# A change to a kernel

A Trainium2 kernel in Tile for eight cores. Each change is traced through the code before it is run; then its result is given, and at the end why.

## The inputs

From the reference program:

~~~python
D_MODEL = 1024
BATCH = 1
SEQ = 512
DEPTH = 1
HEAD_DIM = 64
A_Q_HEADS = 6
A_KV_HEADS = 2
A_GROUPS = A_Q_HEADS // A_KV_HEADS
B_Q_HEADS = 6
B_KV_HEADS = 2
B_GROUPS = B_Q_HEADS // B_KV_HEADS
M_HEADS = 4
N_MEM = 256
GRID_W = 64
Q_BLOCK = 128
WINDOW = 128
ROPE_THETA = 10000.0
N_BRANCHES = 3
N_EXPERTS = 32
TOP_K = 4
D_EXPERT = D_MODEL
SWIGLU_ALPHA = 1.702
SWIGLU_LIMIT = 7.0
MOE_BLOCK = 128
EPS = 1e-6
A_Q = A_Q_HEADS * HEAD_DIM
A_KV = A_KV_HEADS * HEAD_DIM
B_Q = B_Q_HEADS * HEAD_DIM
B_KV = B_KV_HEADS * HEAD_DIM
M_Q = M_HEADS * HEAD_DIM
GATE_W = N_BRANCHES * D_MODEL
IN_WIDTH = A_Q + 2 * A_KV + B_Q + 2 * B_KV + M_Q + GATE_W
kernel_name = "hybrid_gated_gqa_window_memory_moe_encoder"
_drawn_inputs = setup_float32
def setup_float32(seed: int = 0) -> dict:
    key = jax.random.key(0)
    ks = jax.random.split(key, 24)
    f32 = jnp.float32
    w = lambda k, shape, fan_in: jax.random.normal(k, shape, f32) * fan_in ** -0.5
    gain = lambda k, shape: 1.0 + 0.02 * jax.random.normal(k, shape, f32)
    small = lambda k, shape, sc: sc * jax.random.normal(k, shape, f32)
    L = DEPTH
    return {
        "x": jax.random.normal(ks[0], (BATCH, SEQ, D_MODEL), f32),
        "mem": jax.random.normal(ks[1], (BATCH, N_MEM, D_MODEL), f32),
        "norm_mix": gain(ks[2], (L, D_MODEL)),
        "w_in": w(ks[3], (L, D_MODEL, IN_WIDTH), D_MODEL),
        "q_norm_a": gain(ks[4], (L, HEAD_DIM)),
        "k_norm_a": gain(ks[5], (L, HEAD_DIM)),
        "sink_b": small(ks[6], (L, B_Q_HEADS), 0.5),
        "norm_mem": gain(ks[7], (L, D_MODEL)),
        "w_mem_kv": w(ks[8], (L, D_MODEL, 2 * M_Q), D_MODEL),
        "w_branch_a": w(ks[9], (L, A_Q, D_MODEL), A_Q),
        "w_branch_b": w(ks[10], (L, B_Q, D_MODEL), B_Q),
        "w_branch_m": w(ks[11], (L, M_Q, D_MODEL), M_Q),
        "w_out": w(ks[12], (L, D_MODEL, D_MODEL), D_MODEL),
        "norm_ffn": gain(ks[13], (L, D_MODEL)),
        "w_router": w(ks[14], (L, D_MODEL, N_EXPERTS), D_MODEL),
        "b_router": small(ks[15], (L, N_EXPERTS), 0.01),
        "w_gate_up": w(ks[16], (L, N_EXPERTS, D_MODEL, 2 * D_EXPERT), D_MODEL),
        "b_gate_up": small(ks[17], (L, N_EXPERTS, 2 * D_EXPERT), 0.02),
        "w_down": w(ks[18], (L, N_EXPERTS, D_EXPERT, D_MODEL), D_EXPERT),
        "b_down": small(ks[19], (L, N_EXPERTS, D_MODEL), 0.02),
        "norm_final": gain(ks[20], (D_MODEL,)),
    }
def setup_float32(seed=0):
    import zlib
    import numpy as np
    out = dict(_drawn_inputs(seed))
    spreads = {}
    factors = {'norm_mix': 3.018,
     'q_norm_a': 6.422,
     'k_norm_a': 7.023,
     'sink_b': 61.576,
     'norm_mem': 5.471,
     'b_gate_up': 18.361,
     'b_down': 21.312,
     'norm_final': 8.678,
     'norm_ffn': 4.428,
     'b_router': 6.634}
    for name, (base, spread) in spreads.items():
        noise = np.random.default_rng([zlib.crc32(name.encode()), seed]).standard_normal(out[name].shape)
        drawn = base * np.exp(spread * noise) if base else spread * noise
        out[name] = __import__('jax').numpy.asarray(drawn.astype(out[name].dtype))
    for name, factor in factors.items():
        out[name] = (out[name] * factor).astype(out[name].dtype)
    return out
def setup_inputs():
    return {k: jnp.asarray(v).astype(jnp.bfloat16) for k, v in setup_float32(0).items()}
~~~

## The kernel

This version passes the check below. Parts that the changes do not touch are left out, as marked.

~~~python
import numpy as np
import ml_dtypes
import concourse.bass as bass
from concourse import mybir
BF = mybir.dt.bfloat16
H16 = mybir.dt.float16
F32 = mybir.dt.float32
AF = mybir.ActivationFunctionType
OP = mybir.AluOpType
AX = mybir.AxisListType
GROUPS = [list(range(8))]
EPS = 1e-6
C = 104
def input_shard_spec():
    c8 = ("core_a", "core_b", "hbm")
    return {
        "x": (None, c8, None),
        "w_gate_up": (None, c8, None, None),
        "b_gate_up": (None, c8, None),
        "w_down": (None, c8, None, None),
        "b_down": (None, c8, None),
    }
def _tables():
    s = np.arange(512)
    rows, cols = s // 64, s % 64
    def tab(pos, d):
        inv = np.float32(10000.0) ** (-np.arange(0, d, 2, dtype=np.float32) / np.float32(d))
        ang = pos.astype(np.float32)[:, None] * inv[None, :].astype(np.float32)
        c, sn = np.cos(ang), np.sin(ang)
        return np.concatenate([c, c], 1), np.concatenate([-sn, sn], 1)
    ca1, sa1 = tab(rows, 32)
    ca2, sa2 = tab(cols, 32)
# ... lines 33 to 39 left out
    p = np.arange(128)
    ident = np.eye(128, dtype=np.float32)
    sel = np.zeros((128, 3, 6), np.float32)
    hi = p // 64
# ... lines 44 to 49 left out
    iota = np.tile(np.arange(128, dtype=np.float32), (128, 1))
    e2 = ((p[:, None] % 64) == (p[None, :] % 64)).astype(np.float32)
    h1 = np.concatenate([ident, e2], 1).astype(np.float16)
    h2 = np.concatenate([tri, iota, sel.reshape(128, 18)], 1).astype(np.float16)
    return rope, win, h1, h2
def kernel(tc, ins, outs):
    nc = tc.nc
# ... lines 57 to 65 left out
    def order(b, a, sync=False):
        cls = mybir.DependencyClass.Sync if sync else mybir.DependencyClass.NoSync
        raw = lambda v: v if isinstance(v, mybir.Instruction) else v.ins
        tc.add_manual_dep(raw(b), raw(a).name,
                          mybir.DependencyInfo(cls, mybir.DependencyReason.DATA), reason="order")
    def last_ins():
        return nc.cur_bb.bb.instructions[-1]
    bulk_log = []
    DEPTH = 4
    def bulk(out, in_, free=False):
        ins_ = nc.sync.dma_start(out=out, in_=in_)
        if not free and len(bulk_log) >= DEPTH:
            order(ins_, bulk_log[-DEPTH], sync=True)
        bulk_log.append(ins_)
        return ins_
    with tc.sbuf_pool(name="wp", bufs=10) as wp, tc.sbuf_pool(name="cst", bufs=1) as cp, \
            tc.psum_pool(name="ps", bufs=8) as pp:
        ta_cm = tc.sbuf_pool(name="ta", bufs=1)
        tp = ta_cm.__enter__()
        ap = tp
        def bank(shape, dt=F32):
            return pp.tile(shape, dt, name="bk", tag="bk")
        def wtile():
            return wp.tile([128, 4096], BF, name="w", tag="w")
        warm = cp.tile([128, 1], F32, name="warm")
        nc.vector.memset(warm[:], 0.0)
        x2 = cp.tile([128, 512], BF, name="x2")
        nc.sync.dma_start(out=x2[0:64, :], in_=x[:, 0:512])
        nc.scalar.dma_start(out=x2[64:128, :], in_=x[:, 512:1024])
        h1 = cp.tile([128, 256], H16, name="h1")
        nc.sync.dma_start(out=h1[:], in_=h1_d[:, :])
        ident, e2 = h1[:, 0:128], h1[:, 128:256]
        gmix = ap.tile([128, 512], BF, name="gmix")
        for h in range(2):
            nc.scalar.dma_start(out=gmix[h * 64:(h + 1) * 64, :],
                                in_=ins["norm_mix"][0][h * 512:(h + 1) * 512].unsqueeze(0).broadcast_to([64, 512]))
        wkv_t = wtile()
        wkv = wkv_t[:].rearrange("p (k c) -> p k c", k=8)
        for k4 in range(2):
# ... lines 105 to 108 left out
        rp = ap.tile([128, 128], F32, name="rp")
        nc.sync.dma_start(out=rp[:], in_=rope_d[bass.ds(pid_sp, 1)].rearrange("a p f -> (a p) f"))
        gq = ap.tile([128, 2, 64], BF, name="gq")
        nc.gpsimd.dma_start(out=gq[0:64, 0, :], in_=ins["q_norm_a"][0].unsqueeze(0).broadcast_to([64, 64]))
        nc.gpsimd.dma_start(out=gq[0:64, 1, :], in_=ins["k_norm_a"][0].unsqueeze(0).broadcast_to([64, 64]))
        h2c = cp.tile([128, 274], H16, name="h2c")
        nc.sync.dma_start(out=h2c[:], in_=h2_d[:, :])
        tri, iota, sel = h2c[:, 0:128], h2c[:, 128:256], h2c[:, 256:274]
        wq_t = [wtile() for _ in range(2)]
        wq = [t[:].rearrange("p (k c) -> p k c", k=4) for t in wq_t]
        for (t, a, b) in ((0, 0, 4), (1, 0, 2), (1, 2, 4)):
# ... lines 120 to 123 left out
        win = ap.tile([128, 512], BF, name="win")
# ... lines 125 to 127 left out
        grow = ap.tile([16, 128], BF, name="grow")
        nc.sync.dma_start(out=grow[0:8, :], in_=ins["norm_mem"][0].rearrange("(k p) -> k p", p=128))
        nc.sync.dma_start(out=grow[8:16, :], in_=ins["norm_ffn"][0].rearrange("(k p) -> k p", p=128))
        snk = ap.tile([128, 6], BF, name="snk")
        nc.sync.dma_start(out=snk[:], in_=ins["sink_b"][0].unsqueeze(0).broadcast_to([128, 6]))
        mem = ap.tile([128, 2, 1024], BF, name="mem", tag="m4", bufs=2)
        nc.sync.dma_start(out=mem[:], in_=ins["mem"][0].rearrange("(c p) d -> p c d", p=128))
        wms = ap.tile([128, 8, 64], BF, name="wms")
        nc.sync.dma_start(out=wms[:], in_=ins["w_mem_kv"][0][:, bass.ds(pid_sp * 64, 64)].rearrange("(k p) c -> p k c", p=128))
        wg_t = wtile()
        wg = wg_t[:, 0:3072].rearrange("p (k c) -> p k c", k=8)
        for j in range(2):
            bulk(wg[:, j * 4:j * 4 + 4, :], w_in[j * 512:(j + 1) * 512, bass.ds(pid_sp * 384 + 1536, 384)]
                 .rearrange("(k p) c -> p k c", p=128))
        wb = [wtile() for _ in range(2)]
        wb4 = [t[:].rearrange("p (i n) -> p i n", i=4) for t in wb]
        bulk(wb4[0][:, 3, :], ins["w_branch_m"][0][0:128, :])
# ... lines 145 to 150 left out
        wr = ap.tile([128, 8, 32], BF, name="wr")
        nc.sync.dma_start(out=wr[:], in_=ins["w_router"][0].rearrange("(k p) c -> p k c", p=128))
        wo = [wtile() for _ in range(2)]
        for j in range(4):
            bulk(wo[j // 2][:, (j % 2) * 2048:(j % 2 + 1) * 2048].rearrange("p (k c) -> p k c", k=2),
                 ins["w_out"][0][j * 256:(j + 1) * 256, :].rearrange("(k p) c -> p k c", p=128))
        gffn = cp.tile([128, 512], BF, name="gffn")
        gfin = cp.tile([128, 512], BF, name="gfin")
        for t, v in ((gffn, ins["norm_ffn"][0]), (gfin, ins["norm_final"])):
            for h in range(2):
                nc.sync.dma_start(out=t[h * 64:(h + 1) * 64, :],
                                  in_=v[h * 512:(h + 1) * 512].unsqueeze(0).broadcast_to([64, 512]))
        br = cp.tile([128, 32], BF, name="br")
        nc.sync.dma_start(out=br[:], in_=ins["b_router"][0].unsqueeze(0).broadcast_to([128, 32]))
        bgr = cp.tile([64, 128], BF, name="bgr")
        nc.sync.dma_start(out=bgr[:], in_=ins["b_gate_up"][0].rearrange("e (c f) -> (e c) f", f=128))
        ys = cp.tile([128, 4, 1024], H16, name="ys", tag="big8", bufs=4)
        nc.gpsimd.dma_start(out=ys[C:C + 1].rearrange("p e c -> p (e c)"),
                            in_=ins["b_down"][0].rearrange("(o e) c -> o (e c)", o=1))
        def load_gu(e, q):
            t = wtile()
            src = ins["w_gate_up"][0, e].rearrange("(k p) c -> p k c", p=128)
            for hh in range(4):
                bulk(t[:, hh * 1024:(hh + 1) * 1024].rearrange("p (k c) -> p k c", k=2),
                     src[:, hh * 2:(hh + 1) * 2, q * 512:(q + 1) * 512])
            return t[:].rearrange("p (k c) -> p k c", k=8)
        def load_dn(e, q):
            t = wtile()
            src = ins["w_down"][0, e].rearrange("(k p) c -> p k c", p=128)
            for hh in range(4):
                bulk(t[:, hh * 1024:(hh + 1) * 1024].rearrange("p (k c) -> p k c", k=1),
                     src[:, q * 4 + hh:q * 4 + hh + 1, :])
            return t[:].rearrange("p (k c) -> p k c", k=4)
        hT_all = cp.tile([128, 8, 512], H16, name="hT_all", tag="big8", bufs=4)
        h2a = cp.tile([128, 8, 512], H16, name="h2a", tag="big8", bufs=4)
        kv = ap.tile([128, 8, 256], H16, name="kv")
        gT = ap.tile([128, 8, 192], H16, name="gT")
        Ga = cp.tile([128, 8, 32], H16, name="Ga")
        kmv = ap.tile([128, 8, 128], H16, name="kmv")
        cc_cm = tc.collective(replica_groups=GROUPS, shared_outs=[kv[:], hT_all[:], gT[:], h2a[:], Ga[:], kmv[:]], sems=6)
        cc = cc_cm.__enter__()
        sent = []
        def exchange(i, dst, src, **how):
            cc.remote_dma_broadcast_einops(dst, src, remote_sem=cc.sems[i], **how)
            sent.append(last_ins())
            cc.wait_inc(cc.sems[i], 16, acquire=[dst])
        ET = mybir.EngineType
        ms_cm = tc.manual_schedule(engines={ET.PE, ET.Activation, ET.DVE, ET.Pool})
        ms_cm.__enter__()
        zz = cp.tile([128, 128], BF, name="zz")
# ... lines 201 to 203 left out
        def keep_warm(n, src):
            bw = bank([128, 4, 128])
            for _ in range(n):
                nc.tensor.matmul(bw[:], src[:, 0:128], src[:, 0:128].unsqueeze(1).broadcast_to([128, 4, 128]), start=True, stop=True)
        mhalf = cp.tile([128, 1], F32, name="mhalf")
        nc.vector.memset(mhalf[:], -0.5)
        expo = cp.tile([128, 1], F32, name="expo")
        nc.vector.memset(expo[0:64], -0.5)
        nc.vector.memset(expo[64:128], 0.0)
        m2 = cp.tile([128, 128], F32, name="m2")
        nc.vector.tensor_scalar(out=m2[:], in0=e2, scalar1=1.0 / 1024, scalar2=None, op0=OP.mult)
        identb = ap.tile([128, 128], BF, name="identb")
        nc.vector.tensor_copy(identb[:], ident)
        ones = cp.tile([128, 128], H16, name="ones")
        nc.gpsimd.memset(ones[:], 1.0)
        ident32 = cp.tile([128, 128], F32, name="ident32")
        nc.gpsimd.tensor_copy(ident32[:], ident)
        gsw = ap.tile([128, 2, 64], BF, name="gsw")
        nc.gpsimd.memset(gsw[64:128], 1.0)
        gv, gw = (t[0:64].rearrange("p s (a b c) -> p (s a) b c", a=2, b=2) for t in (gq, gsw))
        for b in range(2):
            nc.gpsimd.tensor_copy(gw[:, :, b, :], gv[:, :, 1 - b, :])
        ct = ap.tile([128, 2, 64], F32, name="ct")
        st = ap.tile([128, 2, 64], F32, name="st")
        def rstd_half(src, name, warm_n=0):
            junk = tp.tile([128, 512], BF, name="junk", tag="junk")
            ss = tp.tile([128, 1], F32, name="ss_" + name)
            nc.scalar.activation(junk[:], src, AF.Square, accum_out=ss[:])
            pm = bank([128, 1])
            nc.tensor.matmul(pm[:], m2[:], ss[:], start=True, stop=True)
            r = tp.tile([128, 1], F32, name="r_" + name)
            nc.vector.tensor_scalar(out=ss[:], in0=pm[:], scalar1=EPS, scalar2=None, op0=OP.add)
            nc.gpsimd.tensor_tensor(out=r[:], in0=ss[:], in1=mhalf[:], op=OP.pow)
            return r
        keep_warm(8, zz[:])
        r1 = rstd_half(x2[:], "x")
        keep_warm(5, zz[:])
        h16 = tp.tile([128, 512], H16, name="h16")
        nc.vector.scalar_tensor_tensor(out=h16[:], in0=x2[:], scalar=r1[:], in1=gmix[:], op0=OP.mult, op1=OP.mult)
        nc.gpsimd.tensor_tensor(out=ct[:], in0=rp[:, 0:64].unsqueeze(1).broadcast_to([128, 2, 64]), in1=gq[:], op=OP.mult)
        nc.gpsimd.tensor_tensor(out=st[:], in0=rp[:, 64:128].unsqueeze(1).broadcast_to([128, 2, 64]), in1=gsw[:], op=OP.mult)
        ph = bank([128, 4, 128], H16)
        for c in range(4):
            nc.tensor.transpose(ph[:, c, :], h16[:, c * 128:(c + 1) * 128], ident)
        hT = ap.tile([128, 8, 64], H16, name="hT")
        nc.vector.tensor_copy(hT[:].rearrange("p (h c) t -> p c h t", h=2), ph[:].rearrange("p c (h t) -> p c h t", h=2))
        def swapped(ap2, heads, a):
            return ap2.rearrange("p (h b c) -> p h b c", h=heads * a, b=2)
        def rope_parts(pz, pzs, nh, gi, name):
            def scratch(nm):
                if nh == 6:
                    return tp.tile([128, 512], F32, name=nm + name, tag="scr2", bufs=4)[:, 0:384].rearrange("p (h d) -> p h d", h=6)
                return tp.tile([128, nh, 64], F32, name=nm + name)[:]
            sq, t1, t2 = scratch("sq"), scratch("t1"), scratch("t2")
            bc = lambda t: t[:, gi, :].unsqueeze(1).broadcast_to([128, nh, 64])
            hd = lambda p: p.rearrange("p (h d) -> p h d", d=64)
            nc.scalar.activation(sq.rearrange("p h d -> p (h d)"), pz, AF.Square, scale=0.125)
            nc.vector.tensor_tensor(out=t2, in0=hd(pzs), in1=bc(st), op=OP.mult)
            return sq, t1, t2, lambda: nc.vector.tensor_tensor(out=t1, in0=hd(pz), in1=bc(ct), op=OP.mult)
        bkv = bank([128, 512])
        bks = bank([128, 128])
        for k in range(8):
            l = hT[:, k, :]
            for b in range(2):
                o = slice(b * 64, b * 64 + 64)
                nc.tensor.matmul(bkv[o, 0:256], l, wkv[:, k, b * 256:(b + 1) * 256], start=(k == 0), stop=(k == 7))
            for s in range(2):
                for b in range(2):
                    o = slice(b * 64, b * 64 + 64)
                    ov = swapped(bks[o, :], 2, 2 - b)
                    wv = swapped(wkv[:, k, b * 256:b * 256 + 128], 2, 2 - b)
                    nc.tensor.matmul(ov[:, :, s, :], l, wv[:, :, 1 - s, :], start=(k == 0 and s == 0),
                                     stop=(k == 7 and s == 1), skip_group_check=True)
        pay = ap.tile([128, 256], H16, name="pay")
        k16 = tp.tile([128, 2, 64], H16, name="k16")
        sqk, t1k, t2k, mul1k = rope_parts(bkv[:, 0:128], bks[:], 2, 1, "k")
        nc.scalar.copy(pay[:, 128:256], bkv[:, 128:256])
        ssk = tp.tile([128, 2], F32, name="ssk")
        nc.vector.tensor_reduce(out=ssk[:], in_=sqk, axis=AX.X, op=OP.add)
        nc.vector.tensor_scalar(out=ssk[:], in0=ssk[:], scalar1=EPS, scalar2=None, op0=OP.add)
        fack = tp.tile([128, 2], F32, name="fack")
        nc.gpsimd.tensor_tensor(out=fack[:], in0=ssk[:], in1=expo[:].broadcast_to([128, 2]), op=OP.pow)
        mul1k()
        nc.vector.tensor_tensor(out=t1k, in0=t1k, in1=t2k, op=OP.add)
        nc.vector.tensor_tensor(out=k16[:], in0=t1k, in1=fack[:].unsqueeze(2).broadcast_to([128, 2, 64]), op=OP.mult)
        bq = bank([128, 512])
        bqs = bank([128, 384])
# ... lines 291 to 310 left out
        g16 = tp.tile([16, 128], H16, name="g16")
        pgt_ = bank([128, 16], H16)
        gcol = tp.tile([128, 16], F32, name="gcol")
# ... lines 314 to 320 left out
        q16 = tp.tile([128, 6, 64], H16, name="q16")
# ... lines 322 to 325 left out
        qm16 = tp.tile([128, 128], H16, name="qm16")
        nc.scalar.copy(qm16[:], bq[:, 384:512])
        ssq = tp.tile([64, 6], F32, name="ssq")
        nc.vector.tensor_reduce(out=ssq[:], in_=sqq[0:64], axis=AX.X, op=OP.add)
        nc.vector.tensor_scalar(out=ssq[:], in0=ssq[:], scalar1=EPS, scalar2=None, op0=OP.add)
        fq = tp.tile([64, 6], F32, name="fq")
# ... lines 332 to 337 left out
        qT = tp.tile([128, 2, 192], H16, name="qT")
        nc.vector.tensor_copy(qT[:].rearrange("p b (i t) -> p i b t", i=3), pq[:, 0:3].rearrange("p i (b t) -> p i b t", b=2))
        qmT = tp.tile([128, 128], H16, name="qmT")
        nc.scalar.copy(qmT[:], pq[:, 3])
        memT = tp.tile([128, 8, 256], BF, name="memT", tag="m4", bufs=2)
        ms = tp.tile([128, 2], F32, name="ms")
# ... lines 344 to 356 left out
        fs6 = tp.tile([128, 3, 6], F32, name="fs6")
        nc.vector.scalar_tensor_tensor(out=fs6[:], in0=pf[:].unsqueeze(1).broadcast_to([128, 3, 6]), scalar=128.0,
                                       in1=sel.rearrange("p (a b) -> p a b", a=3), op0=OP.mult, op1=OP.mult)
        fs = tp.tile([128, 3], F32, name="fs")
# ... lines 361 to 364 left out
        wmg = tp.tile([128, 8, 64], H16, name="wmg")
        snk3 = cp.tile([128, 3], F32, name="snk3")
        tsel = tp.tile([128, 3, 6], F32, name="tsel")
# ... lines 368 to 393 left out
        def sm_a(key, ps_s, ncol, sink, fac=None):
            m = tp.tile([128, 1], F32, name="m", tag="m", bufs=6)
            nc.vector.tensor_reduce(out=m[:], in_=ps_s, axis=AX.X, op=OP.max)
            nb = tp.tile([128, 1], F32, name="nb", tag="nb", bufs=6)
            sm = tp.tile([128, 1], F32, name="sm", tag="sm", bufs=6)
            P = tp.tile([128, ncol], H16, name="P", tag="P%d" % ncol, bufs=3 if ncol == 512 else 2)
# ... lines 400 to 408 left out
            if sink is not None:
                es = tp.tile([128, 1], F32, name="es", tag="es", bufs=3)
                nc.scalar.activation(es[:], sink, AF.Exp, bias=nb[:])
            sc[key] = (P, sm, es)
        def sm_b(key, ncol):
            P, sm, es = sc[key]
            if es is not None:
                nc.vector.tensor_tensor(out=sm[:], in0=sm[:], in1=es[:], op=OP.add)
            rc = tp.tile([128, 1], F32, name="rc", tag="rc", bufs=4)
            nc.vector.reciprocal(rc[:], sm[:])
            Pn = tp.tile([128, ncol], H16, name="Pn", tag="Pn%d" % ncol, bufs=3 if ncol == 512 else 2)
            nc.vector.tensor_scalar(out=Pn[:], in0=P[:], scalar1=rc[:], scalar2=None, op0=OP.mult)
            sc[key] = Pn
        oT = tp.tile([128, 8, 64], H16, name="oT")
        PT = [tp.tile([128, 8, 128], H16, name="PT%d" % T, tag="scr2", bufs=4) for T in range(3)]
        def pt_tile(T):
            pt = bank([128, 8, 128], H16)
            for R in range(8):
                for bi in range(2):
                    nc.tensor.transpose(pt[bi * 64:(bi + 1) * 64, R, :], sc["P", T, bi][:, R * 64:(R + 1) * 64], ident)
            return pt
        def pt_copy(T, pt):
            nc.vector.tensor_copy(PT[T][:, 0:4, :], pt[:, 0:4, :])
            nc.scalar.copy(PT[T][:, 4:8, :], pt[:, 4:8, :])
        gs = ap.tile([128, 8, 192], H16, name="gs")
        def gates(i):
            pz = bank([128, 8, 64])
            for k in range(8):
                nc.tensor.matmul(pz[:], wg[:, k, i * 128:(i + 1) * 128], hT_all[:, :, k * 64:(k + 1) * 64],
                                 start=(k == 0), stop=(k == 7))
            return pz
        def gates_act(i, pz):
            nc.scalar.activation(gs[:, :, i * 64:(i + 1) * 64], pz[:], AF.Tanh, scale=0.5)
        def A_(T, bi):
            sm_a(("P", T, bi), sc[T, bi][:], 512, snk3[:, T:T + 1] if bi == 1 else None, fs[:, T:T + 1] if bi == 0 else None)
        def B_(T, bi):
            sm_b(("P", T, bi), 512)
# ... lines 446 to 449 left out
        mr = tp.tile([128, 2], F32, name="mr")
# ... lines 451 to 466 left out
        pay2 = ap.tile([128, 2, 64], H16, name="pay2")
# ... lines 468 to 486 left out
        kmT = tp.tile([128, 2, 256], H16, name="kmT")
# ... lines 488 to 508 left out
        def pv_one(T, osl, qsl, g):
            og = slice(g * 64, g * 64 + 64)
            for R in range(8):
                for bi in range(2):
                    kr = slice(bi * 64, bi * 64 + 64)
                    nc.tensor.matmul(po[bi][og, osl], kv[kr, R, 128 + g * 64:128 + (g + 1) * 64], PT[T][kr, R, qsl],
                                     start=(R == 0), stop=(R == 7))
        pv_one(0, slice(0, 128), slice(0, 128), 0)
        pv_one(1, slice(0, 128), slice(0, 128), 1)
        for g in range(2):
            pv_one(2, slice(128, 192), slice(g * 64, g * 64 + 64), g)
        ptm = bank([128, 4, 128], H16)
        for j in range(2):
            for c in range(2):
                nc.tensor.transpose(ptm[:, j * 2 + c, :], sc["P", "m", j][:, c * 128:(c + 1) * 128], ident)
        for bi in range(2):
            eng = (nc.vector.tensor_copy, nc.scalar.copy)[bi]
            eng(oT[:, 3 * bi:3 * bi + 3, :], po[bi][:].rearrange("p (i t) -> p i t", i=3))
        PTm = tp.tile([128, 4, 128], H16, name="PTm")
        nc.vector.tensor_copy(PTm[:], ptm[:])
        mT = tp.tile([128, 8, 64], H16, name="mT")
        mm_ = [tp.tile([128, 8, 64], H16, name="mm%d" % b) for b in range(3)]
        pbr = [bank([128, 8, 64]) for _ in range(3)]
        def branch(b, ks):
            for R in range(8):
                for i, k in enumerate(ks):
                    nc.tensor.matmul(pbr[b][:, R, :], wbr[k][:, R * 128:(R + 1) * 128], oT[:, k, :],
                                     start=(i == 0), stop=(i == len(ks) - 1))
        def gate_mul(b, Rs):
            nc.vector.scalar_tensor_tensor(out=mm_[b][:, Rs], in0=g24[:, b * 8 + Rs.start:b * 8 + Rs.stop, :], scalar=1.0,
                                           in1=pbr[b][:, Rs], op0=OP.add, op1=OP.mult)
        branch(0, (0, 1, 2))
        gate_mul(0, slice(0, 8))
        pom = bank([128, 2, 64])
        for j in range(2):
            for c in range(2):
                for hp in range(2):
                    r = slice(hp * 64, hp * 64 + 64)
                    nc.tensor.matmul(pom[r, j, :], kmv[:, 4 + 2 * j + hp, c * 64:(c + 1) * 64],
                                     PTm[:, j * 2 + c, hp * 64:(hp + 1) * 64], start=(c == 0), stop=(c == 1))
        nc.scalar.copy(oT[:, 6:8, :], pom[:])
        branch(1, (3, 4, 5))
        gate_mul(1, slice(0, 8))
        branch(2, (6, 7))
        nc.vector.tensor_tensor(out=mm_[0][:], in0=mm_[0][:], in1=mm_[1][:], op=OP.add)
        keep_warm(6, zz[:])
        pxo = bank([128, 512])
        for hh in range(2):
            Rs = slice(hh * 4, hh * 4 + 4)
            gate_mul(2, Rs)
            nc.vector.tensor_tensor(out=mT[:, Rs], in0=mm_[0][:, Rs], in1=mm_[2][:, Rs], op=OP.add)
            for R in range(hh * 4, hh * 4 + 4):
                for h in range(2):
                    nc.tensor.matmul(pxo[h * 64:(h + 1) * 64, :], mT[:, R, :],
                                     wo[R // 4][:, (R % 4) * 1024 + h * 512:(R % 4) * 1024 + (h + 1) * 512],
                                     start=(R == 0), stop=(R == 7))
        xn = cp.tile([128, 512], F32, name="xn")
        nc.vector.scalar_tensor_tensor(out=xn[:], in0=pxo[:], scalar=0.5, in1=x2[:], op0=OP.mult, op1=OP.add)
        wr32 = ap.tile([128, 8, 32], F32, name="wr32")
        nc.gpsimd.tensor_tensor(out=wr32[:], in0=wr[:], in1=gcol[:, 8:16].unsqueeze(2).broadcast_to([128, 8, 32]), op=OP.mult)
        bgT = cp.tile([128, 64], F32, name="bgT")
        bgf = tp.tile([64, 128], H16, name="bgf")
        nc.gpsimd.tensor_copy(bgf[:], bgr[:])
        p2 = bank([128, 4, 128])
        for c in range(4):
            nc.tensor.transpose(p2[:, c, :], xn[:, c * 128:(c + 1) * 128], ident32[:])
        r2 = rstd_half(xn[:], "x2")
        xnT = tp.tile([128, 4, 128], F32, name="xnT", tag="scr2", bufs=4)
        nc.scalar.copy(xnT[:, 0:2], p2[:, 0:2])
        nc.vector.tensor_copy(xnT[:, 2:4], p2[:, 2:4])
        h2s = ap.tile([128, 512], H16, name="h2s")
# ... lines 580 to 585 left out
        lg = tp.tile([128, 32], F32, name="lg")
        nc.vector.scalar_tensor_tensor(out=lg[:], in0=pl[:], scalar=r2[:], in1=br[:], op0=OP.mult, op1=OP.add)
        v8 = tp.tile([128, 8], F32, name="v8")
        nc.vector.max(out=v8[:], in_=lg[:])
        nv = tp.tile([128, 1], F32, name="nv")
        nc.vector.tensor_scalar(out=nv[:], in0=v8[:, 0:1], scalar1=-1.0, scalar2=None, op0=OP.mult)
        ex = tp.tile([128, 32], F32, name="ex")
        nc.scalar.activation(ex[:], lg[:], AF.Exp, bias=nv[:])
        gsum = tp.tile([128, 1], F32, name="gsum")
        eg = tp.tile([128, 32], F32, name="eg")
        nc.vector.scalar_tensor_tensor(out=eg[:], in0=lg[:], scalar=v8[:, 3:4], in1=ex[:], op0=OP.is_ge, op1=OP.mult,
                                       accum_out=gsum[:])
        rg = tp.tile([128, 1], F32, name="rg")
        nc.vector.reciprocal(rg[:], gsum[:])
        G = ap.tile([128, 32], H16, name="G")
# ... lines 601 to 604 left out
        psb = bank([128, 64], H16)
        nc.tensor.transpose(psb[:], bgf[:], ident[0:64, 0:64])
        nc.scalar.copy(bgT[:], psb[:])
        keep_warm(14, h2s[:])
        ms_cm.__exit__(None, None, None)
        ta_cm.__exit__(None, None, None)
        tm_cm = tc.sbuf_pool(name="tm", bufs=1, reuse_waits="tile")
        tp = tm_cm.__enter__()
        Gl = cp.tile([128, 8, 4], H16, name="Gl")
        nc.vector.tensor_copy(Gl[:], Ga[:, :, bass.ds(pid_dve * 4, 4)])
        mk = cp.tile([128, 8, 4], H16, name="mk")
        nc.vector.tensor_scalar(out=mk[:], in0=Gl[:], scalar1=0.0, scalar2=None, op0=OP.is_gt)
        pp_ = bank([128, 8, 4])
        nc.tensor.matmul(pp_[:], tri[0:64, :], mk[0:64], start=True, stop=False, skip_group_check=True)
        for R in range(7):
            nc.tensor.matmul(pp_[:, R + 1:8, :], ones[0:64, :], mk[0:64, R:R + 1, :].broadcast_to([64, 7 - R, 4]),
                             start=False, stop=(R == 6), skip_group_check=True)
        pen = tp.tile([128, 8, 4], F32, name="pen")
        nc.vector.tensor_scalar(out=pen[:], in0=mk[:], scalar1=-4096.0, scalar2=4096.0, op0=OP.mult, op1=OP.add)
        pos = cp.tile([128, 8, 4], F32, name="pos")
        nc.vector.tensor_tensor(out=pos[:], in0=pp_[:], in1=pen[:], op=OP.add)
        ST = cp.tile([128, 4, 512], H16, name="ST")
        Ss, Sgs = [None] * 4, [None] * 4
        def select(e):
            S = tp.tile([128, 8, C], H16, name="S", tag="S", bufs=2)
            for hh in range(2 if e == 0 else 1):
                Rs = slice(hh * 4, hh * 4 + 4) if e == 0 else slice(0, 8)
                n = Rs.stop - Rs.start
                nc.vector.tensor_tensor(out=S[:, Rs], in0=iota[:, 0:C].unsqueeze(1).broadcast_to([128, n, C]),
                                        in1=pos[:, Rs, e:e + 1].broadcast_to([128, n, C]), op=OP.is_equal)
            Sg = tp.tile([64, 8, C + 2], H16, name="Sg", tag="Sg", bufs=2)
            nc.gpsimd.tensor_tensor(out=Sg[:, :, 0:C], in0=S[0:64], in1=Gl[0:64, :, e:e + 1].broadcast_to([64, 8, C]), op=OP.mult)
            nc.gpsimd.tensor_copy(Sg[:, :, C:C + 1], Gl[0:64, :, e:e + 1])
            Ss[e], Sgs[e] = S, Sg
        def gather(e):
            S = Ss[e]
            pg = [bank([128, 4, C]) for _ in range(2)]
            for c in range(4):
                for R in range(8):
                    for h in range(2):
                        r = slice(h * 64, h * 64 + 64)
                        nc.tensor.matmul(pg[h][:, c, :], h2a[r, R, c * 128:(c + 1) * 128], S[r, R, :],
                                         start=(R == 0), stop=(R == 7))
            xs = tp.tile([128, 8, C], H16, name="xs", tag="xs", bufs=2)
            nc.vector.tensor_copy(xs[:, 0:4], pg[0][:])
            nc.scalar.copy(xs[:, 4:8], pg[1][:])
            return xs
        def slot_side(e):
            pst = bank([128, 8, 64], H16)
            for R in range(8):
                nc.tensor.transpose(pst[0:C + 1, R, :], Sgs[e][:, R, 0:C + 1], ident[0:64, 0:64])
            nc.scalar.copy(ST[0:C + 1, e, :], pst[0:C + 1].rearrange("p r t -> p (r t)"))
        def gate_up(e, xs):
            act = tp.tile([128, 8, C], H16, name="act", tag="act", bufs=2)
            for hf in range(2):
                wgq = load_gu(e, hf)
                wlq = load_gu(e, 2 + hf)
                pgt = bank([128, 4, C])
                plt = bank([128, 4, C])
                for wt, pt in ((wgq, pgt), (wlq, plt)):
                    for f in range(4):
                        for k in range(8):
                            nc.tensor.matmul(pt[:, f, :], wt[:, k, f * 128:(f + 1) * 128], xs[:, k, :],
                                             start=(k == 0), stop=(k == 7))
                gt = tp.tile([128, 4, C], H16, name="gt", tag="gt", bufs=2)
                lt = tp.tile([128, 4, C], H16, name="lt", tag="lt", bufs=2)
                th = tp.tile([128, 4, C], H16, name="th", tag="th", bufs=2)
                for f in range(4):
                    bg = bgT[:, e * 16 + hf * 4 + f:e * 16 + hf * 4 + f + 1]
                    nc.vector.tensor_scalar(out=gt[:, f], in0=pgt[:, f], scalar1=bg, scalar2=7.0, op0=OP.add, op1=OP.min)
                nc.scalar.activation(th[:], gt[:], AF.Tanh, scale=0.851)
                for f in range(4):
                    bl = bgT[:, e * 16 + 8 + hf * 4 + f:e * 16 + 8 + hf * 4 + f + 1]
                    nc.vector.tensor_scalar(out=lt[:, f], in0=plt[:, f], scalar1=bl, scalar2=7.0, op0=OP.add, op1=OP.min)
                nc.vector.tensor_scalar(out=lt[:], in0=lt[:], scalar1=-7.0, scalar2=1.0, op0=OP.max, op1=OP.add)
                nc.vector.tensor_tensor(out=lt[:], in0=lt[:], in1=gt[:], op=OP.mult)
                nc.vector.scalar_tensor_tensor(out=act[:, hf * 4:hf * 4 + 4].rearrange("p a b -> p (a b)"),
                                               in0=th[:].rearrange("p a b -> p (a b)"), scalar=1.0,
                                               in1=lt[:].rearrange("p a b -> p (a b)"), op0=OP.add, op1=OP.mult)
            return act
        def down(e, act):
            wdq = [load_dn(e, 0), load_dn(e, 1)]
            pd = [bank([128, 512]) for _ in range(2)]
            for f in range(8):
                for h in range(2):
                    nc.tensor.matmul(pd[h][0:C], act[:, f, :], wdq[f // 4][:, f % 4, h * 512:(h + 1) * 512],
                                     start=(f == 0), stop=(f == 7))
            for h in range(2):
                nc.scalar.activation(ys[0:C, e, h * 512:(h + 1) * 512], pd[h][0:C], AF.Copy, scale=0.5)
        yp = None
        def partial_combine():
            for R in range(8):
                pc = bank([128, 512])
                for j in range(3):
                    for h in range(2):
                        nc.tensor.matmul(pc[h * 64:(h + 1) * 64, :], ST[0:C + 1, j, R * 64:(R + 1) * 64],
                                         ys[0:C + 1, j, h * 512:(h + 1) * 512], start=(j == 0), stop=(j == 2))
                dst, srcv = yp[:, :, R, :], pc[:].rearrange("p (a f) -> p a f", a=2)
                if R % 2 == 0:
                    nc.vector.tensor_copy(dst, srcv)
                else:
                    nc.scalar.copy(dst, srcv)
        select(0)
        xs = gather(0)
        for e in range(3):
            act = gate_up(e, xs)
            slot_side(e)
            select(e + 1)
            xs = gather(e + 1)
            down(e, act)
        yp = cp.tile([128, 2, 8, 256], H16, name="yp", tag="big8", bufs=4)
        slot_side(3)
        partial_combine()
        act = gate_up(3, xs)
        yr = [cp.tile([128, 8, 256], H16, name="yr%d" % a) for a in range(2)]
        fa = [cp.tile([128, 8, 256], BF, name="fa%d" % a) for a in range(2)]
        with tc.collective(replica_groups=GROUPS, shared_outs=[t[:] for t in yr + fa], sems=4) as cc:
            x3 = tp.tile([128, 512], F32, name="x3")
            ss3 = tp.tile([128, 2], F32, name="ss3")
            for a in range(2):
                wd = wtile()
                wd4 = wd[:].rearrange("p (k h f) -> p k h f", k=8, h=2)
                srcd = ins["w_down"][0, 3].rearrange("(k p) c -> p k c", p=128)
                for kk in range(2):
                    for h in range(2):
                        bulk(wd4[:, kk * 4:kk * 4 + 4, h],
                             srcd[:, kk * 4:kk * 4 + 4, h * 512 + a * 256:h * 512 + (a + 1) * 256])
                pd = bank([128, 2, 256])
                for f in range(8):
                    nc.tensor.matmul(pd[0:C], act[:, f, :], wd4[:, f], start=(f == 0), stop=(f == 7))
                ysv = ys[0:C, 3].rearrange("p (h a f) -> p a h f", h=2, a=2)[:, a]
                nc.scalar.activation(ysv[:, 0], pd[0:C, 0], AF.Copy, scale=0.5)
                nc.vector.tensor_scalar(out=ysv[:, 1], in0=pd[0:C, 1], scalar1=0.5, scalar2=None, op0=OP.mult)
                for R in range(0, 8, 2):
                    pc = bank([128, 2, 256])
                    for i in range(2):
                        for h in range(2):
                            nc.tensor.matmul(pc[h * 64:(h + 1) * 64, i, :], ST[0:C + 1, 3, (R + i) * 64:(R + i + 1) * 64],
                                             ys[0:C + 1, 3, h * 512 + a * 256:h * 512 + (a + 1) * 256],
                                             start=(i == 0), stop=False, skip_group_check=True)
                    if R % 4 == 0:
                        nc.vector.tensor_tensor(out=yp[:, a, R:R + 2, :], in0=pc[:], in1=yp[:, a, R:R + 2, :], op=OP.add)
                    else:
                        nc.tensor.matmul(pc[:].rearrange("p a b -> p (a b)"), ident,
                                         yp[:, a, R:R + 2, :].rearrange("p a b -> p (a b)"), start=False, stop=True,
                                         skip_group_check=True)
                        nc.scalar.copy(yp[:, a, R:R + 2, :], pc[:])
                cc.remote_dma_broadcast_einops(yr[a][:], yp[:, a], remote_sem=cc.sems[a], rearrange="R p S f -> S p R f")
                cc.wait_inc(cc.sems[a], 16, acquire=[yr[a][:]])
            for a in range(2):
                psum = bank([128, 256])
                for R in range(8):
                    nc.tensor.matmul(psum[:], ident, yr[a][:, R, :], start=(R == 0), stop=(R == 7))
                asl = slice(a * 256, (a + 1) * 256)
                nc.vector.tensor_tensor(out=x3[:, asl], in0=psum[:], in1=xn[:, asl], op=OP.add)
                junk = tp.tile([128, 256], BF, name="junk3", tag="junk3", bufs=2)
                nc.scalar.activation(junk[:], x3[:, asl], AF.Square, accum_out=ss3[:, a:a + 1])
# ... lines 762 to 764 left out
            r3 = tp.tile([128, 1], F32, name="r3")
            nc.vector.tensor_scalar(out=r3[:], in0=pm[:], scalar1=EPS, scalar2=None, op0=OP.add)
            nc.gpsimd.tensor_tensor(out=r3[:], in0=r3[:], in1=mhalf[:], op=OP.pow)
            fo = tp.tile([128, 512], BF, name="fo")
            ov = outs[0][0].rearrange("(r t) (h c) -> h t r c", t=64, h=2)
            for a in range(2):
                asl = slice(a * 256, (a + 1) * 256)
                nc.vector.scalar_tensor_tensor(out=fo[:, asl], in0=x3[:, asl], scalar=r3[:], in1=gfin[:, asl],
                                               op0=OP.mult, op1=OP.mult)
                cc.remote_dma_broadcast_einops(fa[a][:], fo[:, asl], remote_sem=cc.sems[2 + a], repeat="R p f -> S p R f")
                cc.wait_inc(cc.sems[2 + a], 16, acquire=[fa[a][:]])
                for h in range(2):
                    eng = nc.sync if h == 0 else nc.scalar
                    eng.dma_start(out=ov[h][:, :, asl], in_=fa[a][h * 64:(h + 1) * 64])
        tm_cm.__exit__(None, None, None)
~~~

## The check

Each version is built for the chip and then run in the instruction-level simulator with its race detector on. The run must end, and the outputs must be finite and agree with the reference within bounds. A version can fail by a data race, a semaphore race, a deadlock, NaN or inf, wrong values, a read of memory that it has not written, or a refusal by the build. The simulator fills memory that was never written with NaN and refuses most reads of bytes that still belong to an earlier tile. Tile gives a tile its slot at its first write; tiles of one tag take their slots in the order in which the code first writes them, while other ready work may be reordered; a deadlock over slots is found when the kernel is built.

## Change 1, to the kernel above

~~~diff
--- before.py
+++ after.py
@@ -10,7 +10,7 @@
 AX = mybir.AxisListType
 GROUPS = [list(range(8))]
 EPS = 1e-6
-C = 104
+C = 64
 def input_shard_spec():
     c8 = ("core_a", "core_b", "hbm")
     return {
@@ -623,21 +623,37 @@
         nc.vector.tensor_scalar(out=pen[:], in0=mk[:], scalar1=-4096.0, scalar2=4096.0, op0=OP.mult, op1=OP.add)
         pos = cp.tile([128, 8, 4], F32, name="pos")
         nc.vector.tensor_tensor(out=pos[:], in0=pp_[:], in1=pen[:], op=OP.add)
+        pcnt = bank([128, 8, 4])
+        nc.tensor.matmul(pcnt[0:1], ones[0:64, 0:1], mk[0:64], start=True, stop=True)
+        cnt = tp.tile([1, 4], F32, name="cnt")
+        nc.vector.tensor_reduce(out=cnt[:], in_=pcnt[0:1].rearrange("p r e -> p e r"), axis=AX.X, op=OP.add)
+        nr = tp.tile([1, 5], F32, name="nr")
+        nc.vector.tensor_scalar(out=nr[:, 0:4], in0=cnt[:], scalar1=float(C), scalar2=None, op0=OP.is_gt)
+        for j in range(2, 512 // C + 1):
+            nc.vector.scalar_tensor_tensor(out=nr[:, 0:4], in0=cnt[:], scalar=float(j * C), in1=nr[:, 0:4], op0=OP.is_gt, op1=OP.add)
+        nc.vector.tensor_reduce(out=nr[:, 4:5], in_=nr[:, 0:4], axis=AX.X, op=OP.max)
+        nri = cp.tile([1, 5], mybir.dt.int32, name="nri")
+        nc.vector.tensor_copy(nri[:], nr[:])
+        ENG = [ET.PE, ET.Activation, ET.DVE, ET.Pool, ET.SP]
+        n_more = nc.values_load(nri[0:1, 4:5], engines=ENG, min_val=0, max_val=512 // C)
         ST = cp.tile([128, 4, 512], H16, name="ST")
         Ss, Sgs = [None] * 4, [None] * 4
-        def select(e):
+        def select_slots(e, posv, parts):
             S = tp.tile([128, 8, C], H16, name="S", tag="S", bufs=2)
-            for hh in range(2 if e == 0 else 1):
-                Rs = slice(hh * 4, hh * 4 + 4) if e == 0 else slice(0, 8)
-                n = Rs.stop - Rs.start
+            n = 8 // parts
+            for hh in range(parts):
+                Rs = slice(hh * n, hh * n + n)
                 nc.vector.tensor_tensor(out=S[:, Rs], in0=iota[:, 0:C].unsqueeze(1).broadcast_to([128, n, C]),
-                                        in1=pos[:, Rs, e:e + 1].broadcast_to([128, n, C]), op=OP.is_equal)
+                                        in1=posv[:, Rs].broadcast_to([128, n, C]), op=OP.is_equal)
             Sg = tp.tile([64, 8, C + 2], H16, name="Sg", tag="Sg", bufs=2)
             nc.gpsimd.tensor_tensor(out=Sg[:, :, 0:C], in0=S[0:64], in1=Gl[0:64, :, e:e + 1].broadcast_to([64, 8, C]), op=OP.mult)
-            nc.gpsimd.tensor_copy(Sg[:, :, C:C + 1], Gl[0:64, :, e:e + 1])
-            Ss[e], Sgs[e] = S, Sg
+            return S, Sg
+        def select(e):
+            Ss[e], Sgs[e] = select_slots(e, pos[:, :, e:e + 1], 2 if e == 0 else 1)
+            nc.gpsimd.tensor_copy(Sgs[e][:, :, C:C + 1], Gl[0:64, :, e:e + 1])
         def gather(e):
-            S = Ss[e]
+            return gather_slots(Ss[e])
+        def gather_slots(S):
             pg = [bank([128, 4, C]) for _ in range(2)]
             for c in range(4):
                 for R in range(8):
@@ -683,6 +699,8 @@
                                                in1=lt[:].rearrange("p a b -> p (a b)"), op0=OP.add, op1=OP.mult)
             return act
         def down(e, act):
+            down_slots(e, act, ys[0:C, e])
+        def down_slots(e, act, dst):
             wdq = [load_dn(e, 0), load_dn(e, 1)]
             pd = [bank([128, 512]) for _ in range(2)]
             for f in range(8):
@@ -690,7 +708,7 @@
                     nc.tensor.matmul(pd[h][0:C], act[:, f, :], wdq[f // 4][:, f % 4, h * 512:(h + 1) * 512],
                                      start=(f == 0), stop=(f == 7))
             for h in range(2):
-                nc.scalar.activation(ys[0:C, e, h * 512:(h + 1) * 512], pd[h][0:C], AF.Copy, scale=0.5)
+                nc.scalar.activation(dst[:, h * 512:(h + 1) * 512], pd[h][0:C], AF.Copy, scale=0.5)
         yp = None
         def partial_combine():
             for R in range(8):
@@ -715,6 +733,30 @@
         yp = cp.tile([128, 2, 8, 256], H16, name="yp", tag="big8", bufs=4)
         slot_side(3)
         partial_combine()
+        with tc.If(n_more > 0):
+            for e in range(4):
+                pos2 = tp.tile([128, 8, 1], F32, name="pos2", tag="pos2")
+                nc.vector.tensor_copy(pos2[:], pos[:, :, e:e + 1])
+                rounds = nc.values_load(nri[0:1, e:e + 1], engines=ENG, min_val=0, max_val=512 // C)
+                with tc.For_i(0, rounds, 1):
+                    nc.vector.tensor_scalar(out=pos2[:], in0=pos2[:], scalar1=-float(C), scalar2=None, op0=OP.add)
+                    S, Sg = select_slots(e, pos2[:], 1)
+                    xs2 = gather_slots(S)
+                    act2 = gate_up(e, xs2)
+                    pst = bank([128, 8, 64], H16)
+                    for R in range(8):
+                        nc.tensor.transpose(pst[0:C, R, :], Sg[:, R, 0:C], ident[0:64, 0:64])
+                    ST2 = tp.tile([128, 512], H16, name="ST2", tag="ST2")
+                    nc.scalar.copy(ST2[0:C], pst[0:C].rearrange("p r t -> p (r t)"))
+                    ys2 = tp.tile([128, 1024], H16, name="ys2", tag="ys2")
+                    down_slots(e, act2, ys2[0:C])
+                    for R in range(8):
+                        pc = bank([128, 512])
+                        for h in range(2):
+                            nc.tensor.matmul(pc[h * 64:(h + 1) * 64, :], ST2[0:C, R * 64:(R + 1) * 64],
+                                             ys2[0:C, h * 512:(h + 1) * 512], start=True, stop=True)
+                        dst = yp[:, :, R, :]
+                        nc.vector.tensor_tensor(out=dst, in0=pc[:].rearrange("p (a f) -> p a f", a=2), in1=dst, op=OP.add)
         act = gate_up(3, xs)
         yr = [cp.tile([128, 8, 256], H16, name="yr%d" % a) for a in range(2)]
         fa = [cp.tile([128, 8, 256], BF, name="fa%d" % a) for a in range(2)]
~~~

### Trace

1. The diff, in order.
   - `C` goes 104 to 64; it sizes S, Sg, xs, act, gt/lt/th, the rows of `ys` and `ST`, and the bias row.
   - A count is added: one PSUM bank `pcnt`, tiles `cnt`, `nr`, `nri`, and `values_load` on five engines.
   - `select`, `gather` and `down` split into `*_slots` helpers with the same tags.
   - A `tc.If` is added with four `tc.For_i` loops, new tags `pos2`, `ST2`, `ys2`, and in-place adds into `yp`.

2. Bias row with C = 64. `ys[C:C + 1]` is now partition 64, filled by a casting DMA from GpSimd, the queue that the Trainium skill's DMA page requires for a cast. ACT writes `ys[0:C, e]`, partitions 0 to 63, so the two are disjoint. `Sgs[e][:, :, C:C + 1]` is column 64 of a 66-wide tile. `slot_side` reads columns 0:65, writes `pst[0:65]`, and copies to `ST[0:65]`. `partial_combine` contracts over 65 rows, all written. The last stage also reads `ST[0:C + 1, 3]` and row 64 of `ys[.., 3]`; both exist.

3. Does capacity 64 lose tokens? There are 512 tokens with top 4 of 32, so the mean is 64 per expert and overflow is normal. Correctness therefore rests on the loop. `pcnt[0:1]` is M=1, K=64, with an output of 8×4 = 32 fp32 columns in one bank: `ones[0:64, 0:1]` against `mk[0:64]`, both fp16. One `start=True, stop=True` matmul writes every column that is read. The reduction over R reads only partition 0 and gives cnt[e].

4. Rounds by hand. `nr` starts as (cnt > 64); `range(2, 9)` adds (cnt > 128) up to (cnt > 512).
   - cnt 64 gives 0.
   - cnt 65 gives 1, and cnt 128 gives 1.
   - cnt 129 gives 2.
   - cnt 512 gives 7.

   This is ceil(cnt/64) − 1, within `max_val=8`. Column 4 is the maximum of the four, written before the int32 copy of all five columns. Every byte of `nri` is written before the loads, and `nri` is in `cp`, which outlives the If. `ET` was bound earlier, before `ms_cm`.

5. Positions in the loop. `pos2` copies `pos[:, :, e:e+1]`, and each trip subtracts 64 before selecting. On the first trip, positions 64..127 become 0..63 and match `iota[:, 0:64]`; earlier ones are negative and do not match. On the second trip 128..191 match. On the seventh trip 448 is subtracted, so 448..511 match. Unselected tokens carry at least 4096, and 4096 − 448 = 3648 matches nothing. Whether ranks start at 0 depends on `tri` from `_tables`, partly left out, but the main pass uses the same `pos` with the same iota start. No token is taken twice.

6. Shapes in the new select. `posv[:, Rs]` is [128, n, 1] broadcast to [128, n, 64]. `n` is 4 for e = 0 with `parts` 2, otherwise 8. `pos2[:]` is already [128, 8, 1]. The loop's Sg leaves columns 64 and 65 unwritten, but the transpose reads `Sg[:, R, 0:C]`, columns 0..63. `ST2[0:C]` and `ys2[0:C]` are written in rows 0..63 and read in rows 0..63. No unwritten read appears here.

7. Is the bias added twice? It enters only through row 64 in the main pass, where Gl carries the gate for every token routed to e, overflow included. The loop contracts over 64 rows without it. The factor 0.5 is applied by `down_slots`. The output `pc[h*64:..]` is token-in-block by half, the same arrangement as `partial_combine`, and `dst = yp[:, :, R, :]` matches it. The sum is complete.

8. Operands and banks. The DVE add takes `pc` from PSUM and `dst` from SBUF, so one PSUM input, as the Trainium skill's PSUM page allows. The two `pc` matmuls write quadrants 0-1 and 2-3, so one start does not clear the other's bits. `gather_slots` contracts over rows 0:64 into pg[0] and 64:128 into pg[1]; the different row tiles stay in different banks. Gate tiles use 4×64 = 256 fp32 columns. GpSimd touches only SBUF.

9. Slots: does `xs` starve? `xs` has two slots. xs(3) is written before the If and read by `gate_up(3, xs)` after it, so it holds one slot throughout. Each of the four bodies writes one xs tile and finishes reading it within the body, using the other. Slots come from a free pool, not a fixed alternation, so four bodies in a row can reuse the same one. S and Sg have two each, and the Sg of e = 3 is read by `slot_side(3)` before the If. `act` is not held across. `w` needs four tiles plus two per body against ten slots. For `bk`, a body holds few at once, against eight.

10. `yp` is the fourth tile of `big8` with four slots, after `ys`, `hT_all` and `h2a`, so it displaces nothing that the loop reads. `h2a` and `Gl` are therefore still intact. `partial_combine` writes `yp` before the adds, and the last stage reads it afterwards; these are tile accesses that Tile orders, loop-carried ones being separated by the back edge's drain and barrier. `pos2` has one slot per tag: the next expert's copy waits for the preceding loop.

11. Do `bulk`'s manual edges cross the blocks badly? `order(ins_, bulk_log[-DEPTH], sync=True)` makes the first four loads of the e = 0 body depend on loads before the If, and the first four of `gate_up(3)` after the If depend on loads inside the e = 3 loop. If the branch is skipped or runs zero trips, those source loads never execute. Ordinary tile dependencies cross the same borders: wtile slots freed in the body are rewritten after it, so the block-level mechanism must serve such edges already. Whether a manual edge takes that same route is not visible in the printed lines, so this remains the main doubt. Inside a body, edges go forward among its own 24 loads.

12. Different trip counts per core. The body contains no collective or remote DMA, so cores need not agree. The later `tc.collective` exchanges into `yr` and `fa`, fresh `cp` tiles that no loop touches. The closing of the first collective is in left-out lines and is not judged. SBUF growth is small: `ST2` 1 KiB, `ys2` 2 KiB and little else, against smaller S, xs and act tiles.

13. Weighing. The arithmetic of overflow, the bias row, shapes and slots all close on printed lines. The riskiest new access is the in-place add on `yp`, closed by `partial_combine()` writing every R block first and by Tile's ordering of the loops. The residual risk is the manual edges across If and For_i, which could surface as a build refusal or a hang. The forecast is a pass with moderate confidence.

Verdict before the run: it passes the check (chance of passing: 64 in 100).

### Result

The version deadlocked.

~~~text
concourse.bass_interp.DeadlockException: Deadlock detected!
Tile xs_2183 (needed by I-2083, BassTileConditionalBlock from kernel.py::736) is waiting for a slot of tag 'xs' (without tag= or offset=, a tile's tag is its name) of pool 'tm' (bufs=2); only 1 of that tag's slots is held (by xs_1975), but this control-flow block can't start until as many are free as its body uses.
If the tiles on a line above must be live at the same time, raise bufs= for their tag or give some of them another tag.
Core 0, ins I-3522, InstDMACopy from kernel.py::76 deadlocked waiting for instruction I-3464, InstDMACopy from kernel.py::76 to complete in instruction I-3522
Core 0, ins I-3522, InstDMACopy from kernel.py::76 deadlocked waiting for instruction I-3105, InstDMACopy from kernel.py::76 to start in instruction I-3522
Core 0, ins I-3524, InstDMACopy from kernel.py::76 deadlocked waiting for instruction I-3466, InstDMACopy from concourse/ke
~~~

## Trying a fix

The message names tag `xs` of pool `tm`, `bufs=2`: the conditional block from kernel.py::736 (`with tc.If(n_more > 0):`) needs `xs_2183`, while `xs_1975` holds one slot. `xs_1975` is the result of `gather(3)`, read only by `gate_up(3, xs)` after the If. The If's four `gather_slots(S)` calls write four `xs` tiles, so the block claims both slots before it starts. One is free; the holder waits for code behind the block. The added call `xs2 = gather_slots(S)`, on the main pass's tag, sets this off. The DMA waits from line 76 are likely consequences; the last is cut. One repair is to keep the body off the held tag. Moving `gate_up(3, xs)` ahead would merely hold `act`, another two-slot tag that the body uses.

~~~diff
--- before.py
+++ after.py
@@ -654,5 +654,5 @@
         def gather(e):
             return gather_slots(Ss[e])
-        def gather_slots(S):
+        def gather_slots(S, tag="xs", bufs=2):
             pg = [bank([128, 4, C]) for _ in range(2)]
             for c in range(4):
@@ -662,5 +662,5 @@
                         nc.tensor.matmul(pg[h][:, c, :], h2a[r, R, c * 128:(c + 1) * 128], S[r, R, :],
                                          start=(R == 0), stop=(R == 7))
-            xs = tp.tile([128, 8, C], H16, name="xs", tag="xs", bufs=2)
+            xs = tp.tile([128, 8, C], H16, name="xs", tag=tag, bufs=bufs)
             nc.vector.tensor_copy(xs[:, 0:4], pg[0][:])
             nc.scalar.copy(xs[:, 4:8], pg[1][:])
@@ -742,5 +742,5 @@
                     nc.vector.tensor_scalar(out=pos2[:], in0=pos2[:], scalar1=-float(C), scalar2=None, op0=OP.add)
                     S, Sg = select_slots(e, pos2[:], 1)
-                    xs2 = gather_slots(S)
+                    xs2 = gather_slots(S, "xs2", 1)
                     act2 = gate_up(e, xs2)
                     pst = bank([128, 8, 64], H16)
~~~

The body now claims one slot of `xs2`, which nothing outside holds, and `xs_1975` may live across the If. No other tag in which the body takes a new slot has a tile that lives across it. The new slot costs 8 × 64 × 2 = 1024 bytes per partition, while `C` = 64 has shrunk S, `xs` and `act`. The risk left is a fault hidden so far: `bulk`'s manual edges that leave the nested loops. A pass is somewhat likelier than not. Chance of passing: 66 in 100.

The patched version passed the check.

The run confirms that taking the loop's `xs` tiles off the held tag cures the fault, and that the `bulk` edges can stay for this check; the patched version was not run on a chip. The whole change is kept, at the price of one more slot, which the tiles of all four loops share. Keeping the body off the held tag is not the only repair that the message offers: it also names a higher `bufs=`. No run tested that, and `bufs=3` on `xs` may not be enough: the block needed both of two slots for its four tiles, and might need all three of three. No run tested moving `gate_up(3, xs)`.

## Why change 1 failed

The rule comes from the message: a conditional block starts only when the slots that its whole body uses are free, so a tile whose reader stands behind the block must leave that many. Before the change there was no block: each `gather(e + 1)` asked for one slot, and the tile two gathers back had already been read by its `gate_up`.

On a chip. The build stops while the instructions are being ordered, so no program exists and nothing reaches a chip.

The trace in hindsight. Step 9 went wrong. It noticed that xs(3) "holds one slot throughout", then closed with "Slots come from a free pool, not a fixed alternation, so four bodies in a row can reuse the same one." It assumed that slots are claimed body by body, and never asked what the enclosing `If` must hold before it starts.

Step 11 made the manual edges across the blocks the main doubt. The patched version leaves those edges as they were and passes, so they alone were not the fault. Step 13 repeats the error of step 9 when it counts slots among the things that "all close on printed lines".

A smaller slip is in step 4: ceil(cnt/64) − 1 gives −1 at cnt 0, while the code gives 0. It is harmless.

To carry over. When a Tile kernel gains an If or loop that reuses tags from straight-line code, list the tiles of those tags that are written before the block and read after it, and check that the slots left cover what the whole block uses. Where they do not, give the block's tiles their own tag, or the shared tag enough slots for the block and for the tiles held across it; before moving the later reader ahead of the block, check which tags its own result would hold.
